# A change to a kernel

A Trainium2 kernel in Tile. Each change is traced through the code before it is run; then its result is given, and at the end why.

## The inputs

From the reference program:

~~~python
D_MODEL = 2048
BATCH = 1
SEQ = 256
DEPTH = 2
CHUNK = 64
HEAD_DIM = 128
A_Q_HEADS = 8
A_KV_HEADS = 2
A_WINDOW = 128
A_PREV_CHUNKS = A_WINDOW // CHUNK
B_HEADS = 4
B_QK_DIM = HEAD_DIM // 2
B_V_DIM = HEAD_DIM
B_QBLOCK = 128
C_HEADS = 4
C_PREV_CHUNKS = 8
REL_CLIP = 256
FFN_HIDDEN = int(math.ceil(8 * D_MODEL / 3 / 256)) * 256
ROPE_THETA = 10000.0
LN_EPS = 1e-5
DEEPNORM_ALPHA = (2 * DEPTH) ** 0.25
DEEPNORM_BETA = (8 * DEPTH) ** -0.25
NEG_INF = -1e30
A_Q_W = A_Q_HEADS * HEAD_DIM
A_KV_W = A_KV_HEADS * HEAD_DIM
B_QK_W = B_HEADS * 2 * B_QK_DIM
B_V_W = B_HEADS * B_V_DIM
C_W = C_HEADS * HEAD_DIM
IN_SPLITS = [A_Q_W, A_KV_W, A_KV_W, B_QK_W, B_QK_W, B_V_W, C_W, C_W, C_W]
V_SEGMENTS = (2, 5, 8)
IN_WIDTH = sum(IN_SPLITS)
IN_OFFSETS = [int(o) for o in np.cumsum(IN_SPLITS)[:-1]]
kernel_name = "hybrid_chunk_causal_gated_trunk"
_drawn_inputs = setup_inputs
def setup_inputs(seed: int = 0) -> dict:
    key = jax.random.key(seed)
    ks = jax.random.split(key, 24)
    f32 = jnp.float32
    col_scale = jnp.concatenate([
        jnp.full((w,), DEEPNORM_BETA if i in V_SEGMENTS else 1.0, f32) for i, w in enumerate(IN_SPLITS)])
    nrm = lambda k, shape: jax.random.normal(k, shape, f32)
    return {
        "x": nrm(ks[0], (BATCH, SEQ, D_MODEL)),
        "w_in": nrm(ks[1], (DEPTH, D_MODEL, IN_WIDTH)) * (D_MODEL ** -0.5) * col_scale,
        "sinks": nrm(ks[2], (DEPTH, A_Q_HEADS)) * 0.5,
        "lambda_q1": nrm(ks[3], (DEPTH, B_QK_DIM)) * 0.1,
        "lambda_k1": nrm(ks[4], (DEPTH, B_QK_DIM)) * 0.1,
        "lambda_q2": nrm(ks[5], (DEPTH, B_QK_DIM)) * 0.1,
        "lambda_k2": nrm(ks[6], (DEPTH, B_QK_DIM)) * 0.1,
        "diff_norm_g": 1.0 + 0.02 * nrm(ks[7], (DEPTH, B_V_DIM)),
        "rel_bias": nrm(ks[8], (DEPTH, C_HEADS, 2 * REL_CLIP + 1)) * 0.1,
        "w_br_a": nrm(ks[9], (DEPTH, A_Q_W, D_MODEL)) * (A_Q_W ** -0.5),
        "w_br_b": nrm(ks[10], (DEPTH, B_V_W, D_MODEL)) * (B_V_W ** -0.5),
        "w_br_c": nrm(ks[11], (DEPTH, C_W, D_MODEL)) * (C_W ** -0.5),
        "w_gate": nrm(ks[12], (DEPTH, D_MODEL, 3 * D_MODEL)) * (D_MODEL ** -0.5),
        "b_gate": nrm(ks[13], (DEPTH, 3 * D_MODEL)) * 0.02,
        "w_out": nrm(ks[14], (DEPTH, D_MODEL, D_MODEL)) * (D_MODEL ** -0.5) * DEEPNORM_BETA,
        "ln1_g": 1.0 + 0.02 * nrm(ks[15], (DEPTH, D_MODEL)),
        "ln1_b": 0.02 * nrm(ks[16], (DEPTH, D_MODEL)),
        "w_ffn_in": nrm(ks[17], (DEPTH, D_MODEL, 2 * FFN_HIDDEN)) * (D_MODEL ** -0.5),
        "w_ffn_out": nrm(ks[18], (DEPTH, FFN_HIDDEN, D_MODEL)) * (FFN_HIDDEN ** -0.5) * DEEPNORM_BETA,
        "ln2_g": 1.0 + 0.02 * nrm(ks[19], (DEPTH, D_MODEL)),
        "ln2_b": 0.02 * nrm(ks[20], (DEPTH, D_MODEL)),
    }
def setup_inputs(seed=0):
    import zlib
    import numpy as np
    out = dict(_drawn_inputs(seed))
    spreads = {}
    factors = {'sinks': 62.178,
     'lambda_q1': 3.452,
     'lambda_k1': 3.622,
     'lambda_q2': 4.016,
     'diff_norm_g': 8.0,
     'rel_bias': 42.672,
     'b_gate': 8.0}
    for name, (base, spread) in spreads.items():
        noise = np.random.default_rng([zlib.crc32(name.encode()), seed]).standard_normal(out[name].shape)
        drawn = base * np.exp(spread * noise) if base else spread * noise
        out[name] = __import__('jax').numpy.asarray(drawn.astype(out[name].dtype))
    for name, factor in factors.items():
        out[name] = (out[name] * factor).astype(out[name].dtype)
    return out
~~~

## The kernel

This version passes the check below.

~~~python
import math
from contextlib import ExitStack
import concourse.bass as bass
import concourse.tile as tile
from concourse import mybir
from concourse.masks import make_identity
from concourse._compat import with_exitstack
F32 = mybir.dt.float32
F32R = mybir.dt.float32r
AF = mybir.ActivationFunctionType
ALU = mybir.AluOpType
AX = mybir.AxisListType
P = 128
D = 2048
SEQ = 256
NT = SEQ // P
DEPTH = 2
NCH = 4
CW = 512
FFN = 5632
NFC = FFN // CW
AQ = 8
NHB, NHC = 4, 4
ALPHA = (2 * DEPTH) ** 0.25
EPS = 1e-5
NEG = -1e30
UK = 2
@with_exitstack
def trunk_kernel(ctx: ExitStack, tc: tile.TileContext, x, w_in, sinks, lq1, lk1, lq2, lk2, diff_g,
                 rel_bias, w_br_a, w_br_b, w_br_c, w_gate, b_gate, w_out, ln1_g, ln1_b,
                 w_ffn_in, w_ffn_out, ln2_g, ln2_b, cos_a, sin_a, cos_b, sin_b, out):
    nc = tc.nc
    PS = bass.MemoryType.PSUM
    const = ctx.enter_context(tc.tile_pool(name="const", bufs=1))
    wpool = ctx.enter_context(tc.tile_pool(name="w", bufs=1))
    act = ctx.enter_context(tc.tile_pool(name="act", bufs=1))
    scr = ctx.enter_context(tc.tile_pool(name="scr", bufs=1))
    psA = ctx.enter_context(tc.tile_pool(name="psA", bufs=4, space=PS))
    psX = ctx.enter_context(tc.tile_pool(name="psX", bufs=4, space=PS))
    def split(h, l, src, scale=None):
        if scale is None:
            nc.scalar.copy(h, src)
            nc.vector.tensor_sub(l, src, h.bitcast(F32))
        else:
            nc.scalar.activation(h, src, AF.Copy, scale=scale)
            nc.vector.scalar_tensor_tensor(out=l, in0=src, scalar=scale, in1=h.bitcast(F32),
                                           op0=ALU.mult, op1=ALU.subtract)
    def load_unit(src, k0, c0):
        raw = wpool.tile([P, UK, CW], F32, tag="raw", name="raw", bufs=5)
        h = wpool.tile([P, UK, CW], F32R, tag="wh", name="wh", bufs=6)
        l = wpool.tile([P, UK, CW], F32R, tag="wl", name="wl", bufs=6)
        nc.sync.dma_start(raw, src[k0 * P:(k0 + UK) * P, c0:c0 + CW].rearrange("(k p) n -> p k n", p=P))
        nc.scalar.copy(h, raw)
        nc.vector.tensor_sub(l, raw, h.bitcast(F32))
        return h, l
    side = []
    def pump():
        while side:
            try:
                return next(side[0])
            except StopIteration:
                side.pop(0)
    def drain():
        while side:
            pump()
    def gemm(src, kw0, nk, c0, lhs, tail=0):
        acc = [psA.tile([P, CW], F32, tag="acc", name="acc") for _ in range(NT)]
        def mm3(t, kt, w, j):
            (wh, wl), (ah, al) = w, lhs(kt, t)
            nc.tensor.matmul(acc[t], ah, wh[:, j, :], start=kt == 0, stop=False)
            nc.tensor.matmul(acc[t], ah, wl[:, j, :], start=False, stop=False)
            nc.tensor.matmul(acc[t], al, wh[:, j, :], start=False, stop=kt == nk - 1)
        for k in range(0, nk - tail, UK):
            lhs(k, 0)
            w = load_unit(src, kw0 + k, c0)
            for j in range(UK):
                for t in range(NT):
                    mm3(t, k + j, w, j)
            pump()
        ws = [(k, load_unit(src, kw0 + k, c0)) for k in range(nk - tail, nk, UK)]
        for t in range(NT):
            for k, w in ws:
                for j in range(UK):
                    mm3(t, k + j, w, j)
        return acc
    def tmp(name):
        return scr.tile([P, CW], F32, tag="tmp", name=name, bufs=6)
    def aux(name):
        return psX.tile([P, CW], F32, tag="aux", name=name)
    def bcast(vec, c0, name):
        t = scr.tile([P, CW], F32, tag="bc", name=name, bufs=4)
        nc.gpsimd.dma_start(t, vec[c0:c0 + CW].partition_broadcast(P))
        return t
    def transpose4(src, name):
        pt = aux(name)
        pv = pt.rearrange("p (a b) -> p a b", a=4)
        for i in range(4):
            nc.tensor.transpose(pv[:, i, :], src[:, i * P:(i + 1) * P], ident)
        return pv
    ident = const.tile([P, P], F32, name="ident")
    make_identity(nc, ident)
    xh = [[None] * NT for _ in range(NCH)]
    xl = [[None] * NT for _ in range(NCH)]
    def set_x(c, t, src):
        pv = transpose4(src, "xTp")
        xh[c][t] = act.tile([P, 4, P], F32R, tag=f"xh{c}{t}", name=f"xh{c}{t}")
        xl[c][t] = act.tile([P, 4, P], F32R, tag=f"xl{c}{t}", name=f"xl{c}{t}")
        split(xh[c][t], xl[c][t], pv)
    def x_lhs(kt, t):
        c = kt // 4
        if xh[c][t] is None:
            x0 = [tmp("x0") for _ in range(NT)]
            for u in range(NT):
                nc.sync.dma_start(x0[u], x[0, u * P:(u + 1) * P, c * CW:(c + 1) * CW])
            for u in range(NT):
                set_x(c, u, x0[u])
        return xh[c][t][:, kt % 4, :], xl[c][t][:, kt % 4, :]
    mask_a = const.tile([P, 3 * P], F32, name="mask_a")
    mask_b = const.tile([P, 3 * P], F32, name="mask_b")
    for m in (mask_a, mask_b):
        nc.gpsimd.memset(m, 0.0)
        nc.gpsimd.memset(m[0:64, 64:128], NEG)
        nc.gpsimd.memset(m[0:64, 320:384], NEG)
    nc.gpsimd.memset(mask_a[64:128, 128:192], NEG)
    mhalf = const.tile([P, 1], F32, name="mhalf")
    nc.gpsimd.memset(mhalf, -0.5)
    xdram = None
    for layer in range(DEPTH):
        lam_init = 0.8 - 0.6 * math.exp(-0.3 * layer)
        def head_slots(reg, i0, n):
            ts = [act.tile([P, CW], F32, tag=f"{reg}{i0 + i}", name=f"{reg}{i0 + i}") for i in range(n // 2)]
            return [t[:, j * SEQ:(j + 1) * SEQ] for t in ts for j in range(2)]
        def rope(src, cos, sin, nh, hd):
            half = hd // 2
            w = nh * hd
            sv = src.rearrange("p (h d) -> p h d", d=hd)
            m1, m2 = tmp("rope1"), tmp("rope2")
            a = m1[:, :w].rearrange("p (h d) -> p h d", d=hd)
            b = m2[:, :w].rearrange("p (h d) -> p h d", d=hd)
            nc.vector.tensor_mul(a, sv, cos.unsqueeze(1).broadcast_to([P, nh, hd]))
            nc.vector.tensor_mul(b[:, :, :half], sv[:, :, half:],
                                 sin[:, :half].unsqueeze(1).broadcast_to([P, nh, half]))
            nc.vector.tensor_mul(b[:, :, half:], sv[:, :, :half],
                                 sin[:, half:].unsqueeze(1).broadcast_to([P, nh, half]))
            nc.vector.tensor_add(m1[:, :w], m1[:, :w], m2[:, :w])
            return m1
        def qk_heads(acc, ncols, slots, kind):
            rs = []
            for t in range(NT):
                src = acc[t][:, :ncols]
                if kind == "a":
                    r = rope(src, ca[:, t, :], sa[:, t, :], ncols // P, P)
                elif kind == "b":
                    r = rope(src, cb[:, t, :], sb[:, t, :], ncols // 64, 64)
                else:
                    r = tmp("qk")
                    nc.scalar.copy(r[:, :ncols], src)
                rs.append(r)
            def heads():
                for t, r in enumerate(rs):
                    yield
                    pt = aux("qkT")
                    for i in range(ncols // P):
                        nc.tensor.transpose(pt[:, i * P:(i + 1) * P], r[:, i * P:(i + 1) * P], ident)
                    for i, s in enumerate(slots):
                        nc.scalar.copy(s[:, t * P:(t + 1) * P], pt[:, i * P:(i + 1) * P])
                yield
            side.append(heads())
        def v_heads(acc, col0, slots):
            for i, s in enumerate(slots):
                for t in range(NT):
                    nc.scalar.copy(s[:, t * P:(t + 1) * P], acc[t][:, col0 + i * P:col0 + (i + 1) * P])
        wi = w_in[layer]
        def exps(qs, ks, scale, bias, sk=None):
            e = scr.tile([P, 2, 3 * P], F32, tag="e", name="e", bufs=2)
            for m in range(2):
                ps = aux("s")
                nc.tensor.matmul(ps[:, 0:P], qs[m][:, 0:P], ks[m][:, 0:P], start=True, stop=True)
                nc.tensor.matmul(ps[:, P:3 * P], qs[m][:, P:SEQ], ks[m], start=True, stop=True)
                nc.vector.scalar_tensor_tensor(out=e[:, m, :], in0=ps[:, 0:3 * P], scalar=scale, in1=bias[m],
                                               op0=ALU.mult, op1=ALU.add)
            seg = [e[:, :, 0:P], e[:, :, P:3 * P]]
            nm = scr.tile([P, NT, 2], F32, tag="nm", name="nm", bufs=4)
            for t in range(NT):
                nc.vector.tensor_reduce(nm[:, t, :], seg[t], AX.X, ALU.max, negate=True)
            if sk is not None:
                nc.vector.tensor_tensor(nm, nm, nsink[:, sk].unsqueeze(1).broadcast_to([P, NT, 2]), ALU.min)
            sm = scr.tile([P, NT, 2], F32, tag="sm", name="sm", bufs=4)
            for t in range(NT):
                for m in range(2):
                    nc.scalar.activation(seg[t][:, m, :], seg[t][:, m, :], AF.Exp, bias=nm[:, t, m:m + 1],
                                         accum_out=sm[:, t, m:m + 1])
            if sk is not None:
                es = scr.tile([P, NT, 2], F32, tag="es", name="es", bufs=4)
                nc.vector.tensor_add(es, nm, sink[:, sk].unsqueeze(1).broadcast_to([P, NT, 2]))
                nc.scalar.activation(es, es, AF.Exp)
                nc.vector.tensor_add(sm, sm, es)
            rs = scr.tile([P, NT, 2], F32, tag="rc", name="rc", bufs=4)
            nc.vector.reciprocal(rs, sm)
            return seg, rs
        def wait(n):
            for _ in range(n):
                yield
        def transposed(seg, n):
            pT = scr.tile([P, 2, 3, P], F32, tag="pT", name="pT", bufs=2)
            for m in range(n):
                a = aux("pTp")
                nc.tensor.transpose(a[:, 0:P], seg[0][:, m, :], ident)
                for j in range(2):
                    nc.tensor.transpose(a[:, (1 + j) * P:(2 + j) * P], seg[1][:, m, j * P:(j + 1) * P], ident)
                nc.scalar.copy(pT[:, m, :, :], a[:, 0:3 * P].rearrange("p (j k) -> p j k", j=3))
            return pT
        def pv_heads(seg, rs, vs, yh, yl, i0):
            for t in range(NT):
                nc.vector.tensor_mul(seg[t], seg[t], rs[:, t, :].unsqueeze(2).broadcast_to([P, 2, P * (t + 1)]))
            yield from wait(3)
            pT = transposed(seg, 2)
            yield
            py = aux("y")
            yv = py.rearrange("p (m q) -> p m q", m=2)
            for m in range(2):
                v = vs[m].rearrange("p (t d) -> p t d", t=NT)
                nc.tensor.matmul(yv[:, m, 0:P], v[:, 0, :], pT[:, m, 0, :], start=True, stop=True)
                nc.tensor.matmul(yv[:, m, P:SEQ], v[:, 0, :], pT[:, m, 1, :], start=True, stop=False)
                nc.tensor.matmul(yv[:, m, P:SEQ], v[:, 1, :], pT[:, m, 2, :], start=False, stop=True)
            split(yh[:, i0:i0 + 2, :], yl[:, i0:i0 + 2, :], yv)
            yield
        def attn_a(h0, aq, ak, av, yh, yl):
            kv = h0 // 4
            seg, rs = exps([aq[h0], aq[h0 + 1]], [ak[kv]] * 2, P ** -0.5, [mask_a] * 2, slice(h0, h0 + 2))
            yield from pv_heads(seg, rs, [av[kv]] * 2, yh, yl, h0 % 4)
        def attn_c(h0, cq, ck, cv, yh, yl):
            seg, rs = exps([cq[h0], cq[h0 + 1]], [ck[h0], ck[h0 + 1]], P ** -0.5,
                           [relb[:, h0 + i, :] for i in range(2)])
            yield from pv_heads(seg, rs, [cv[h0], cv[h0 + 1]], yh, yl, h0)
        def attn_b(h, bq, bk, bv, yh, yl):
            seg, rs = exps([bq[h][0:64], bq[h][64:128]], [bk[h][0:64], bk[h][64:128]], 64 ** -0.5, [mask_b] * 2)
            nc.vector.tensor_scalar_mul(rs[:, :, 1], rs[:, :, 1], lam)
            for t in range(NT):
                nc.vector.tensor_scalar_mul(seg[t][:, 1, :], seg[t][:, 1, :], rs[:, t, 1:2])
                nc.vector.scalar_tensor_tensor(out=seg[t][:, 0, :], in0=seg[t][:, 0, :], scalar=rs[:, t, 0:1],
                                               in1=seg[t][:, 1, :], op0=ALU.mult, op1=ALU.subtract)
            yield from wait(3)
            pT = transposed(seg, 1)
            yield
            po = aux("o")
            ov = po[:, :SEQ].rearrange("p (t d) -> p t d", t=NT)
            v = bv[h].rearrange("p (t d) -> p t d", t=NT)
            nc.tensor.matmul(ov[:, 0, :], pT[:, 0, 0, :], v[:, 0, :], start=True, stop=True)
            nc.tensor.matmul(ov[:, 1, :], pT[:, 0, 1, :], v[:, 0, :], start=True, stop=False)
            nc.tensor.matmul(ov[:, 1, :], pT[:, 0, 2, :], v[:, 1, :], start=False, stop=True)
            ss = scr.tile([P, NT], F32, tag="ss", name="ss", bufs=4)
            o = tmp("osb")[:, :SEQ].rearrange("p (t d) -> p t d", t=NT)
            for t in range(NT):
                nc.scalar.activation(o[:, t, :], ov[:, t, :], AF.Square, accum_out=ss[:, t:t + 1])
            nc.vector.tensor_scalar(out=ss, in0=ss, scalar1=1.0 / P, scalar2=EPS, op0=ALU.mult, op1=ALU.add)
            rstd = scr.tile([P, NT], F32, tag="ors", name="ors", bufs=4)
            nc.gpsimd.tensor_tensor(rstd, ss, mhalf.broadcast_to([P, NT]), ALU.pow)
            for t in range(NT):
                nc.vector.tensor_scalar_mul(o[:, t, :], ov[:, t, :], rstd[:, t:t + 1])
            yield from wait(3)
            pt = aux("oT")
            for t in range(NT):
                nc.tensor.transpose(pt[:, t * P:(t + 1) * P], o[:, t, :], ident)
            split(yh[:, h, :], yl[:, h, :], pt[:, :SEQ], scale=gcol)
            yield
        def ychunk(i):
            return (act.tile([P, 4, SEQ], F32R, tag=f"rh{i}", name=f"rh{i}"),
                    act.tile([P, 4, SEQ], F32R, tag=f"rl{i}", name=f"rl{i}"))
        aq, ak, av = head_slots("fa", 0, 8), head_slots("fa", 4, 2), head_slots("fa", 5, 2)
        acc = gemm(wi, 0, 16, 1024, x_lhs)
        if layer == 0:
            ca = const.tile([P, NT, P], F32, name="ca")
            sa = const.tile([P, NT, P], F32, name="sa")
            cb = const.tile([P, NT, 64], F32, name="cb")
            sb = const.tile([P, NT, 64], F32, name="sb")
            for dst, src in ((ca, cos_a), (sa, sin_a), (cb, cos_b), (sb, sin_b)):
                nc.sync.dma_start(dst, src.rearrange("(t p) d -> p t d", p=P))
        sink = const.tile([P, AQ], F32, tag="sink", name="sink")
        nc.sync.dma_start(sink, sinks[layer].partition_broadcast(P))
        nsink = const.tile([P, AQ], F32, tag="nsink", name="nsink")
        nc.vector.tensor_scalar_mul(nsink, sink, -1.0)
        lv = const.tile([P, 4, 64], F32, tag="lv", name="lv")
        for i, v in enumerate((lq1, lk1, lq2, lk2)):
            nc.sync.dma_start(lv[:, i, :], v[layer].partition_broadcast(P))
        lp = const.tile([P, 2, 64], F32, tag="lp", name="lp")
        nc.vector.tensor_mul(lp, lv[:, 0::2, :], lv[:, 1::2, :])
        ls = const.tile([P, 2], F32, tag="ls", name="ls")
        nc.vector.tensor_reduce(ls, lp, AX.X, ALU.add)
        le = const.tile([P, 2], F32, tag="le", name="le")
        nc.scalar.activation(le, ls, AF.Exp)
        lam = const.tile([P, 1], F32, tag="lam", name="lam")
        nc.vector.tensor_sub(lam, le[:, 0:1], le[:, 1:2])
        nc.vector.tensor_scalar_add(lam, lam, lam_init)
        gcol = const.tile([P, 1], F32, tag="gcol", name="gcol")
        nc.sync.dma_start(gcol, diff_g[layer].rearrange("(p o) -> p o", o=1))
        nc.vector.tensor_scalar_mul(gcol, gcol, 1.0 - lam_init)
        relb = const.tile([P, NHC, 3 * P], F32, tag="relb", name="relb")
        for h in range(NHC):
            raw = tmp("hank")[:, :SEQ]
            row = rel_bias[layer, h]
            nc.sync.dma_start(raw, bass.AP(row.tensor, row.offset + 129, [[1, P], [1, SEQ]]))
            nc.vector.tensor_add(relb[:, h, 0:P], raw[:, 0:P][:, ::-1], mask_b[:, 0:P])
            nc.vector.tensor_add(relb[:, h, P:3 * P], raw[:, ::-1], mask_b[:, P:3 * P])
        qk_heads(acc, 256, ak, "a")
        v_heads(acc, 256, av)
        acc = gemm(wi, 0, 16, 0, x_lhs)
        qk_heads(acc, 512, aq[0:4], "a")
        y0 = ychunk(0)
        for h0 in (0, 2):
            side.append(attn_a(h0, aq, ak, av, *y0))
        acc = gemm(wi, 0, 16, 512, x_lhs)
        qk_heads(acc, 512, aq[4:8], "a")
        y1 = ychunk(1)
        for h0 in (4, 6):
            side.append(attn_a(h0, aq, ak, av, *y1))
        bk, bq, bv = head_slots("fb", 0, 4), head_slots("fb", 2, 4), head_slots("fb", 4, 4)
        qk_heads(gemm(wi, 0, 16, 2048, x_lhs), 512, bk, "b")
        v_heads(gemm(wi, 0, 16, 2560, x_lhs), 0, bv)
        drain()
        qk_heads(gemm(wi, 0, 16, 1536, x_lhs), 512, bq, "b")
        y2 = ychunk(2)
        for h in range(NHB):
            side.append(attn_b(h, bq, bk, bv, *y2))
        ck, cv, cq = head_slots("fa", 0, 4), head_slots("fa", 2, 4), head_slots("fa", 4, 4)
        qk_heads(gemm(wi, 0, 16, 3584, x_lhs), 512, ck, "c")
        v_heads(gemm(wi, 0, 16, 4096, x_lhs), 0, cv)
        qk_heads(gemm(wi, 0, 16, 3072, x_lhs), 512, cq, "c")
        y3 = ychunk(3)
        for h0 in (0, 2):
            side.append(attn_c(h0, cq, ck, cv, *y3))
        ys = [y0, y1, y2, y3]
        mix = [[None] * NT for _ in range(NCH)]
        mixT = [None] * NCH
        for b, (wbr, nk, y0i) in enumerate(((w_br_a, 8, 0), (w_br_b, 4, 2), (w_br_c, 4, 3))):
            def y_lhs(kt, t, y0i=y0i):
                yh, yl = ys[y0i + kt // 4]
                return yh[:, kt % 4, t * P:(t + 1) * P], yl[:, kt % 4, t * P:(t + 1) * P]
            for c in range(NCH):
                bg = bcast(b_gate[layer], b * D + c * CW, "bg")
                acc = gemm(w_gate[layer], 0, 16, b * D + c * CW, x_lhs)
                gs = []
                for t in range(NT):
                    g = tmp("gate")
                    nc.vector.tensor_add(g, acc[t], bg)
                    nc.scalar.activation(g, g, AF.Sigmoid)
                    gs.append(g)
                if b == 0 and c == 0:
                    drain()
                acc = gemm(wbr[layer], 0, nk, c * CW, y_lhs)
                for t in range(NT):
                    if b == 0:
                        mix[c][t] = act.tile([P, CW], F32, tag=f"fb{c * NT + t}", name=f"mix{c}{t}")
                        nc.vector.tensor_mul(mix[c][t], gs[t], acc[t])
                    else:
                        nc.vector.tensor_mul(gs[t], gs[t], acc[t])
                        nc.vector.tensor_add(mix[c][t], mix[c][t], gs[t])
                if b == 2:
                    mixT[c] = ychunk(c)
                    for t in range(NT):
                        pv = transpose4(mix[c][t], "mixTp")
                        s = slice(t * P, (t + 1) * P)
                        split(mixT[c][0][:, :, s], mixT[c][1][:, :, s], pv)
        def new_stats():
            return [scr.tile([P, NCH, 6], F32, tag="bst", name="bst", bufs=4) for _ in range(NT)]
        def norm_params(gv, bv_):
            def load(v, c, i):
                if i < 6:
                    t = act.tile([P, CW], F32, tag=f"fa{i}", name="lnp")
                else:
                    t = scr.tile([P, CW], F32, tag="bc", name="lnp", bufs=4)
                nc.gpsimd.dma_start(t, v[c * CW:(c + 1) * CW].partition_broadcast(P))
                return t
            return [(load(gv, c, 2 * c), load(bv_, c, 2 * c + 1)) for c in range(NCH)]
        def layer_norm(t, r, stats, params, finish):
            mv = scr.tile([P, 2], F32, tag="mv", name="mv", bufs=4)
            nc.vector.bn_aggr(mv, stats[t])
            rstd = scr.tile([P, 1], F32, tag="rstd", name="rstd", bufs=4)
            nc.vector.tensor_scalar_add(rstd, mv[:, 1:2], EPS)
            nc.gpsimd.tensor_tensor(rstd, rstd, mhalf, ALU.pow)
            for c in range(NCH):
                g, bb = params[c]
                nc.vector.scalar_tensor_tensor(out=r[c][t], in0=r[c][t], scalar=mv[:, 0:1], in1=g,
                                               op0=ALU.subtract, op1=ALU.mult)
                nc.vector.scalar_tensor_tensor(out=r[c][t], in0=r[c][t], scalar=rstd, in1=bb,
                                               op0=ALU.mult, op1=ALU.add)
                finish(c, t)
        def r_lhs(tiles):
            def f(kt, t):
                a, b = tiles[kt // 4]
                return a[:, kt % 4, t * P:(t + 1) * P], b[:, kt % 4, t * P:(t + 1) * P]
            return f
        r = [[None] * NT for _ in range(NCH)]
        stats = new_stats()
        lnp = norm_params(ln1_g[layer], ln1_b[layer])
        for c in range(NCH):
            xs = []
            for t in range(NT):
                xt = tmp("xres")
                s = x[0] if layer == 0 else xdram
                nc.gpsimd.dma_start(xt, s[t * P:(t + 1) * P, c * CW:(c + 1) * CW])
                xs.append(xt)
            acc = gemm(w_out[layer], 0, 16, c * CW, r_lhs(mixT), tail=8 if c == NCH - 1 else 0)
            for t in range(NT):
                r[c][t] = act.tile([P, CW], F32, tag=f"fb{c * NT + t}", name=f"r{c}{t}")
                nc.vector.scalar_tensor_tensor(out=r[c][t], in0=xs[t], scalar=ALPHA, in1=acc[t],
                                               op0=ALU.mult, op1=ALU.add)
                nc.vector.bn_stats(stats[t][:, c, :], r[c][t])
                if c == NCH - 1:
                    layer_norm(t, r, stats, lnp, lambda c, t: set_x(c, t, r[c][t]))
        if layer < DEPTH - 1:
            xdram = nc.dram_tensor(f"x_res{layer}", [SEQ, D], F32).ap()
            def finish(c, t):
                nc.gpsimd.dma_start(xdram[t * P:(t + 1) * P, c * CW:(c + 1) * CW], r[c][t])
                set_x(c, t, r[c][t])
        else:
            def finish(c, t):
                nc.sync.dma_start(out[0, t * P:(t + 1) * P, c * CW:(c + 1) * CW], r[c][t])
        groups = [range(0, 4), range(4, 8), range(8, NFC)]
        stats = new_stats()
        for gi, grp in enumerate(groups):
            hid = []
            for f in grp:
                accg = gemm(w_ffn_in[layer], 0, 16, f * CW, x_lhs)
                sg = []
                for t in range(NT):
                    s = tmp("sig")
                    nc.scalar.activation(s, accg[t], AF.Sigmoid)
                    nc.vector.tensor_mul(s, s, accg[t])
                    sg.append(s)
                accu = gemm(w_ffn_in[layer], 0, 16, FFN + f * CW, x_lhs)
                hc = ychunk(len(hid))
                for t in range(NT):
                    nc.vector.tensor_mul(sg[t], sg[t], accu[t])
                    pv = transpose4(sg[t], "hidTp")
                    s = slice(t * P, (t + 1) * P)
                    split(hc[0][:, :, s], hc[1][:, :, s], pv)
                hid.append(hc)
            last = gi == len(groups) - 1
            if last:
                lnp = norm_params(ln2_g[layer], ln2_b[layer])
            for c in range(NCH):
                acc = gemm(w_ffn_out[layer], 4 * grp[0], 4 * len(grp), c * CW, r_lhs(hid),
                           tail=(8 if layer < DEPTH - 1 else 12) if last and c == NCH - 1 else 0)
                for t in range(NT):
                    if gi == 0:
                        nc.vector.scalar_tensor_tensor(out=r[c][t], in0=r[c][t], scalar=ALPHA, in1=acc[t],
                                                       op0=ALU.mult, op1=ALU.add)
                    else:
                        nc.vector.tensor_add(r[c][t], r[c][t], acc[t])
                    if last:
                        nc.vector.bn_stats(stats[t][:, c, :], r[c][t])
                        if c == NCH - 1:
                            layer_norm(t, r, stats, lnp, finish)
_INS = ['x', 'w_in', 'sinks', 'lambda_q1', 'lambda_k1', 'lambda_q2', 'lambda_k2', 'diff_norm_g', 'rel_bias',
        'w_br_a', 'w_br_b', 'w_br_c', 'w_gate', 'b_gate', 'w_out', 'ln1_g', 'ln1_b',
        'w_ffn_in', 'w_ffn_out', 'ln2_g', 'ln2_b']
_OUTS = [((1, SEQ, D), 'float32')]
def _rope_tables(dim):
    import numpy as np
    f = np.float32
    pos = np.arange(SEQ, dtype=f)
    inv = f(1.0) / (f(10000.0) ** (np.arange(0, dim, 2, dtype=f) / f(dim)))
    ang = pos[:, None] * inv[None, :]
    cos, sin = np.cos(ang), np.sin(ang)
    return (np.concatenate([cos, cos], -1).astype(f), np.concatenate([-sin, sin], -1).astype(f))
def kernel(**inputs):
    import numpy as _np
    import concourse.bacc as _bacc
    import concourse.tile as _tile
    from concourse import mybir as _mybir
    from concourse.bass_utils import run_bass_kernel_spmd as _run
    nc = _bacc.Bacc("TRN2", target_bir_lowering=False, num_devices=1)
    arrays, args = {}, []
    data = [(name, _np.ascontiguousarray(inputs[name])) for name in _INS]
    for name, dim in (("rope_a", P), ("rope_b", 64)):
        cos, sin = _rope_tables(dim)
        data += [(name + "_cos", cos), (name + "_sin", sin)]
    for name, a in data:
        arrays[f"in_{name}_dram"] = a
        args.append(nc.dram_tensor(f"in_{name}_dram", a.shape, _mybir.dt.from_np(a.dtype), kind="ExternalInput").ap())
    for i, (shape, dtype) in enumerate(_OUTS):
        dt = _mybir.dt.from_np(_np.dtype(dtype))
        args.append(nc.dram_tensor(f"out_{i}_dram", shape, dt, kind="ExternalOutput").ap())
    with _tile.TileContext(nc) as tc:
        trunk_kernel(tc, *args)
    r = _run(nc, [arrays], core_ids=[0])
    got = tuple(r.results[0][f"out_{i}_dram"] for i in range(len(_OUTS)))
    return got[0]
~~~

## The check

Each version is built for the chip and then run in the instruction-level simulator with its race detector on. The run must end, and the outputs must be finite and agree with the reference within bounds. A version can fail by a data race, a semaphore race, a deadlock, NaN or inf, wrong values, a read of memory that it has not written, or a refusal by the build. The simulator fills memory that was never written with NaN and refuses most reads of bytes that still belong to an earlier tile. Tile gives a tile its slot at its first write; tiles of one tag take their slots in the order in which the code first writes them, while other ready work may be reordered; a deadlock over slots is found when the kernel is built. The race detector takes semaphore waits and drains, with what follows from them, as order. Queue order serves between TensorE's matmuls and transposes, except in the row-tile case below; on another engine it does not order a compute instruction's write after an earlier compute instruction's read, whatever the distance. It also counts as data races, when nothing orders them, two engines on one PSUM bank and 32-partition quadrant, reads included; two matmuls from different row tiles of one tiling mode into one bank and quadrant; and two Pool instructions in which different Q7 cores both read or both write the same 16 partitions, the cores being counted from each operand's start partition. A wait on an engine's compute instruction covers its earlier compute instructions. Most reads of SBUF or PSUM bytes last written under another tensor's name are refused, padding included.

## Change 1, to the kernel above

~~~diff
--- before.py
+++ after.py
@@ -45,14 +45,20 @@
             nc.scalar.activation(h, src, AF.Copy, scale=scale)
             nc.vector.scalar_tensor_tensor(out=l, in0=src, scalar=scale, in1=h.bitcast(F32),
                                            op0=ALU.mult, op1=ALU.subtract)
-    def load_unit(src, k0, c0):
+    def block(src, k0, c0):
+        return src[k0 * P:(k0 + UK) * P, c0:c0 + CW].rearrange("(k p) n -> p k n", p=P)
+    def load_raw(src, k0, c0):
         raw = wpool.tile([P, UK, CW], F32, tag="raw", name="raw", bufs=5)
+        nc.sync.dma_start(raw, block(src, k0, c0))
+        return raw
+    def split_unit(raw):
         h = wpool.tile([P, UK, CW], F32R, tag="wh", name="wh", bufs=6)
         l = wpool.tile([P, UK, CW], F32R, tag="wl", name="wl", bufs=6)
-        nc.sync.dma_start(raw, src[k0 * P:(k0 + UK) * P, c0:c0 + CW].rearrange("(k p) n -> p k n", p=P))
         nc.scalar.copy(h, raw)
         nc.vector.tensor_sub(l, raw, h.bitcast(F32))
         return h, l
+    def load_unit(src, k0, c0):
+        return split_unit(load_raw(src, k0, c0))
     side = []
     def pump():
         while side:
@@ -172,7 +178,8 @@
                     nc.scalar.copy(s[:, t * P:(t + 1) * P], acc[t][:, col0 + i * P:col0 + (i + 1) * P])
         wi = w_in[layer]
         def exps(qs, ks, scale, bias, sk=None):
-            e = scr.tile([P, 2, 3 * P], F32, tag="e", name="e", bufs=2)
+            att = scr.tile([P, 2, 2, 3 * P], F32, tag="att", name="att", bufs=2)
+            e, pT = att[:, 0], att[:, 1].rearrange("p m (j k) -> p m j k", j=3)
             for m in range(2):
                 ps = aux("s")
                 nc.tensor.matmul(ps[:, 0:P], qs[m][:, 0:P], ks[m][:, 0:P], start=True, stop=True)
@@ -197,24 +204,22 @@
                 nc.vector.tensor_add(sm, sm, es)
             rs = scr.tile([P, NT, 2], F32, tag="rc", name="rc", bufs=4)
             nc.vector.reciprocal(rs, sm)
-            return seg, rs
+            return seg, rs, pT
         def wait(n):
             for _ in range(n):
                 yield
-        def transposed(seg, n):
-            pT = scr.tile([P, 2, 3, P], F32, tag="pT", name="pT", bufs=2)
+        def transposed(seg, pT, n):
             for m in range(n):
                 a = aux("pTp")
                 nc.tensor.transpose(a[:, 0:P], seg[0][:, m, :], ident)
                 for j in range(2):
                     nc.tensor.transpose(a[:, (1 + j) * P:(2 + j) * P], seg[1][:, m, j * P:(j + 1) * P], ident)
                 nc.scalar.copy(pT[:, m, :, :], a[:, 0:3 * P].rearrange("p (j k) -> p j k", j=3))
-            return pT
-        def pv_heads(seg, rs, vs, yh, yl, i0):
+        def pv_heads(seg, rs, pT, vs, yh, yl, i0):
             for t in range(NT):
                 nc.vector.tensor_mul(seg[t], seg[t], rs[:, t, :].unsqueeze(2).broadcast_to([P, 2, P * (t + 1)]))
             yield from wait(3)
-            pT = transposed(seg, 2)
+            transposed(seg, pT, 2)
             yield
             py = aux("y")
             yv = py.rearrange("p (m q) -> p m q", m=2)
@@ -227,21 +232,21 @@
             yield
         def attn_a(h0, aq, ak, av, yh, yl):
             kv = h0 // 4
-            seg, rs = exps([aq[h0], aq[h0 + 1]], [ak[kv]] * 2, P ** -0.5, [mask_a] * 2, slice(h0, h0 + 2))
-            yield from pv_heads(seg, rs, [av[kv]] * 2, yh, yl, h0 % 4)
+            seg, rs, pT = exps([aq[h0], aq[h0 + 1]], [ak[kv]] * 2, P ** -0.5, [mask_a] * 2, slice(h0, h0 + 2))
+            yield from pv_heads(seg, rs, pT, [av[kv]] * 2, yh, yl, h0 % 4)
         def attn_c(h0, cq, ck, cv, yh, yl):
-            seg, rs = exps([cq[h0], cq[h0 + 1]], [ck[h0], ck[h0 + 1]], P ** -0.5,
+            seg, rs, pT = exps([cq[h0], cq[h0 + 1]], [ck[h0], ck[h0 + 1]], P ** -0.5,
                            [relb[:, h0 + i, :] for i in range(2)])
-            yield from pv_heads(seg, rs, [cv[h0], cv[h0 + 1]], yh, yl, h0)
+            yield from pv_heads(seg, rs, pT, [cv[h0], cv[h0 + 1]], yh, yl, h0)
         def attn_b(h, bq, bk, bv, yh, yl):
-            seg, rs = exps([bq[h][0:64], bq[h][64:128]], [bk[h][0:64], bk[h][64:128]], 64 ** -0.5, [mask_b] * 2)
+            seg, rs, pT = exps([bq[h][0:64], bq[h][64:128]], [bk[h][0:64], bk[h][64:128]], 64 ** -0.5, [mask_b] * 2)
             nc.vector.tensor_scalar_mul(rs[:, :, 1], rs[:, :, 1], lam)
             for t in range(NT):
                 nc.vector.tensor_scalar_mul(seg[t][:, 1, :], seg[t][:, 1, :], rs[:, t, 1:2])
                 nc.vector.scalar_tensor_tensor(out=seg[t][:, 0, :], in0=seg[t][:, 0, :], scalar=rs[:, t, 0:1],
                                                in1=seg[t][:, 1, :], op0=ALU.mult, op1=ALU.subtract)
             yield from wait(3)
-            pT = transposed(seg, 1)
+            transposed(seg, pT, 1)
             yield
             po = aux("o")
             ov = po[:, :SEQ].rearrange("p (t d) -> p t d", t=NT)
@@ -416,19 +421,127 @@
         else:
             def finish(c, t):
                 nc.sync.dma_start(out[0, t * P:(t + 1) * P, c * CW:(c + 1) * CW], r[c][t])
-        groups = [range(0, 4), range(4, 8), range(8, NFC)]
+        sums = {}
+        def sum_tile(i, name):
+            if i < 6:
+                return act.tile([P, 4, P], F32R, tag=f"fa{i}", name=name)
+            if i < 8:
+                i -= 6
+                if i == 0:
+                    sums["pair"] = const.tile([P, 2, 4, P], F32R, tag="relb", name=name)
+                return sums["pair"][:, i]
+            return scr.tile([P, 4, P], F32R, tag="bc", name=name, bufs=4)
+        def x_sums():
+            for c in range(NCH):
+                z = []
+                for t in range(NT):
+                    v = tmp("z").rearrange("p (k q) -> p k q", k=4)
+                    nc.vector.tensor_add(v, xh[c][t].bitcast(F32), xl[c][t].bitcast(F32))
+                    z.append(v)
+                if c % 2:
+                    nc.vector.tensor_sub(z[0], z[0], z[1])
+                    parts = [z[0]]
+                    i = 8 + c - 1
+                else:
+                    a11, a12, a21, a22 = (v[:, j:j + 2, :] for v in z for j in (0, 2))
+                    p, q = (tmp("zs").rearrange("p (k q) -> p k q", k=4) for _ in range(2))
+                    s1, s2, s3, s4 = p[:, 0:2], p[:, 2:4], q[:, 0:2], q[:, 2:4]
+                    nc.vector.tensor_sub(s1, a21, a22)
+                    nc.vector.tensor_sub(s3, a11, a21)
+                    nc.vector.tensor_sub(s2, a11, s1)
+                    nc.vector.tensor_sub(s4, a12, s2)
+                    parts = [p, q]
+                    i = 2 * c
+                yield
+                got = []
+                for v in parts:
+                    h, l = sum_tile(i, "sh"), sum_tile(i + 1, "sl")
+                    i += 2
+                    split(h, l, v)
+                    got.append((h, l))
+                sums[c] = got
+                yield
+        def pair_gemm(src, n1, n2):
+            bank = {}
+            for k in ("p3", "p7", "q5", "q4"):
+                bank[k] = psA.tile([P, CW], F32, tag="acc", name=k)
+            for k in ("p1", "p6", "p2"):
+                bank[k] = psX.tile([P, CW], F32, tag="aux", name=k)
+            todo = dict(p1=4, p2=12, p3=12, p6=4, p7=4, q4=12, q5=12)
+            begun = set()
+            def prod(k, lhs, w):
+                for j in range(UK):
+                    (ah, al), (wh, wl) = lhs(j), w
+                    nc.tensor.matmul(bank[k], ah, wh[:, j, :], start=k not in begun, stop=False)
+                    begun.add(k)
+                    nc.tensor.matmul(bank[k], ah, wl[:, j, :], start=False, stop=False)
+                    todo[k] -= 1
+                    nc.tensor.matmul(bank[k], al, wh[:, j, :], start=False, stop=todo[k] == 0)
+            def part(h, l, j0):
+                return lambda j: (h[:, j0 + j, :], l[:, j0 + j, :])
+            for i in range(2):
+                cs, cp = 2 * i, 2 * i + 1
+                k1, k2, kp = 4 * cs, 4 * cs + 2, 4 * cp
+                A = [[part(xh[cs][t], xl[cs][t], j) for j in (0, 2)] for t in range(NT)]
+                S = [part(h, l, j) for h, l in sums[cs] for j in (0, 2)]
+                s1, s2, s3, s4 = S
+                T = act.tile([P, UK, CW], F32, tag=("rh3", "rl3")[i], name="hub")
+                nc.sync.dma_start(T, block(src, k1, n2))
+                b22 = load_raw(src, k2, n2)
+                u0 = scr.tile([P, UK, CW], F32, tag="att", name="u0", bufs=2)
+                nc.vector.tensor_add(u0, T, b22)
+                prod("p7", s3, split_unit(u0))
+                def grow(kr, c0):
+                    nc.gpsimd.dma_start(T, block(src, kr, c0), accum_op=ALU.add)
+                def four(j0, c0, ks):
+                    w = load_unit(src, kp + j0, c0)
+                    for k, (h, l) in ks:
+                        prod(k, part(h, l, j0), w)
+                X = [(xh[cp][t], xl[cp][t]) for t in range(NT)]
+                N2 = (("q5", X[1]), ("p3", sums[cp][0]))
+                N1 = (("p2", X[0]), ("q4", X[1]))
+                grow(k1, n1)
+                four(0, n2, N2)
+                prod("p1", A[0][0], load_unit(src, k1, n1))
+                prod("q5", s1, split_unit(T))
+                grow(k2, n2)
+                four(2, n2, N2)
+                prod("p3", s4, split_unit(b22))
+                prod("p6", s2, split_unit(T))
+                grow(k2, n1)
+                four(0, n1, N1)
+                prod("p2", A[0][1], load_unit(src, k2, n1))
+                four(2, n1, N1)
+                prod("q4", A[1][1], split_unit(T))
+            p1, v, y, c22 = tmp("p1"), tmp("v"), tmp("y"), tmp("c22")
+            nc.scalar.copy(p1, bank["p1"])
+            nc.vector.tensor_sub(v, bank["p6"], p1)
+            nc.vector.tensor_sub(y, bank["p7"], v)
+            nc.vector.tensor_add(v, bank["q5"], v)
+            nc.vector.tensor_sub(c22, v, bank["p7"])
+            nc.vector.tensor_add(v, bank["p3"], v)
+            nc.vector.tensor_add(p1, bank["p2"], p1)
+            nc.vector.tensor_add(y, bank["q4"], y)
+            return [p1, y], [v, c22]
+        groups = [range(0, 3), range(3, 6), range(6, 9), range(9, NFC)]
         stats = new_stats()
+        side.append(x_sums())
         for gi, grp in enumerate(groups):
             hid = []
             for f in grp:
-                accg = gemm(w_ffn_in[layer], 0, 16, f * CW, x_lhs)
                 sg = []
+                if f == 0:
+                    accg = gemm(w_ffn_in[layer], 0, 16, f * CW, x_lhs)
+                else:
+                    drain()
+                    accg, accu = pair_gemm(w_ffn_in[layer], f * CW, FFN + f * CW)
                 for t in range(NT):
                     s = tmp("sig")
                     nc.scalar.activation(s, accg[t], AF.Sigmoid)
                     nc.vector.tensor_mul(s, s, accg[t])
                     sg.append(s)
-                accu = gemm(w_ffn_in[layer], 0, 16, FFN + f * CW, x_lhs)
+                if f == 0:
+                    accu = gemm(w_ffn_in[layer], 0, 16, FFN + f * CW, x_lhs)
                 hc = ychunk(len(hid))
                 for t in range(NT):
                     nc.vector.tensor_mul(sg[t], sg[t], accu[t])
~~~

### Trace

1. Hunks in order.
- H1: `load_unit` is split into `block`, `load_raw` (tag raw, bufs 5) and `split_unit` (wh, wl, bufs 6).
- H2: tags e and pT merge into tag att, [P,2,2,384] F32, bufs 2.
- H3, H4: `pT` is passed as a view of `att`.
- H5: adds `sum_tile` (tags fa0-5, relb, bc), `x_sums` (tmp), and `pair_gemm` (4 acc, 3 aux, T on rh3/rl3, u0 on att, accumulating DMAs). Groups become 3,3,3,2.
- H6: f>0 uses `pair_gemm`, f==0 keeps `gemm`.

2. H1-H4. The DMA, copy and subtract are the same. `e` is att[:,0] and `pT` is att[:,1], disjoint 3072-byte halves. `pump` runs only `side[0]`, so one att tile is live at a time. `attn_b` writes pT[:,0] and reads only m=0. Closed.

3. Space. att is 6144 B x 2, equal to e plus pT. u0 takes 4096 B of 6144. The fa and bc sums take 2048 B, the old size. `pair` takes 4096 B of relb's 6144. T takes 4096 B, equal to rh3. No growth.

4. `x_sums` algebra, per K block of 4 tiles. a11,a12 come from z[0], and a21,a22 from z[1]. s1=a21-a22, s3=a11-a21, s2=a11-s1, s4=a12-s2. Slots: c=0 uses i=0..3 (fa0-3). c=1 uses i=8,9 (bc). c=2 uses i=4,5,6,7 (fa4, fa5, pair[:,0], pair[:,1]). c=3 uses i=10,11 (bc). bc holds 4 of 4 slots, and its earlier holders, the `bg` tiles and the ln1 params, are finished. tmp: c=0 takes z, z, p, q, which is 4 of 6. It yields 8 times, once per pump of the first `gemm` (8 pumps), and `drain()` precedes `pair_gemm`. All sums are written before they are read.

5. `pair_gemm` algebra. B11=(k1,n1), B12=(k1,n2), B21=(k2,n1), B22=(k2,n2). T starts as B12.
- p7=(a11-a21)(B12+B22)
- q5=s1(B11+B12)
- p6=s2(B11+B12+B22)
- p3=s4·B22
- p1=a11·B11
- p2=a12·B21
- q4=a22(B11+B12+B22+B21)

With v=p6-p1: C11=p2+p1, which is correct.
C21=q4+p7-p6+p1. The B11 coefficient is a22-s2+a11=a21. B12: a22+a11-a21-s2=0. B22: 0. B21: a22. Correct.
C22=q5+p6-p1-p7. B11: s1+s2-a11=0. B12: a11-s3=a21. B22: s2-s3=a22. Correct.
C12=p3+q5+p6-p1. B12: a11. B22: s4+s2=a12. Correct.
Odd blocks: q5 gets X1·W2 and p3 gets (X0-X1)·W2, so C22 gains X1·W2 and C12 gains X0·W2. p2 gets X0·W1 and q4 gets X1·W1. All four outputs are exact in form.

6. Counts. Each `prod` subtracts 2. Per i, p1, p6 and p7 lose 2, for a total of 4. p2, p3, q4 and q5 lose 6, for a total of 12. This matches `todo`. Each product has its own PSUM tile, so each `start` clears only its own bank.

7. PSUM slots. acc has 4 of 4 and aux 3 of 4 live. All seven are read in the closing block, whose four tmp tiles need only earlier tmp tiles released. After return, p1, v, y, c22 and two sig tiles make 6 of 6 tmp slots. `transpose4` uses aux. Each closing VectorE op has one PSUM input. This fits exactly.

8. T and the accumulating DMAs. `grow` is issued from gpsimd; the Trainium skill, "DMA: Bandwidth & Descriptors", ties accumulation to that queue and warns that an accumulate must wait on any other access of the same bytes. Each `grow` writes tile T, so Tile draws edges from the load, from `tensor_add(u0, T, b22)` and from both `split_unit(T)` reads. The dtypes are F32 on both sides, so there is no cast. Groups hold at most 3 chunks, so hid uses rh0-2 and rh3/rl3 are free once mixT[3] is read.

9. Can `b22` starve tag raw (bufs 5)? Trip i=0 in code order:
- b22 is raw #1.
- `four(0,n2)` is #2, the p1 load is #3, and `four(2,n2)` is #4.
- `split_unit(b22)` then releases #1.
- #5, #6, #7 follow.

At most 4 are requested before the release, and #2-#4 free early. Slots come from a free pool. Even in strict rotation, #6 is the first to reuse b22's slot, and it comes after the split. No cycle. wh/wl tiles are consumed in order by TensorE.

10. Tag reuse across phases. `norm_params(ln2)` runs in the last group after the final `pair_gemm` (f=10), so fa0-5 and bc are released by then. The next layer's relb write follows the last read of `pair`. `sums` is rebuilt per layer. xh/xl are rewritten only in `finish`, after all reads. The down projection uses nk=12,12,12,8 with kw0=0,12,24,36, and 36+8=44=FFN/128.

11. The `tail` line is unchanged: `tail=(8 if layer < DEPTH - 1 else 12) if last and c == NCH - 1 else 0`. The last group was range(8,11), with nk=12. It is now range(9,11), with nk=8.
- Layer 0: tail=8, `range(0,0,2)` is empty, and `range(0,8,2)` gives 4 units. Fine.
- Layer 1, c=3: tail=12, so nk-tail=-4. The first loop is empty. `ws` covers k=-4,-2,0,2,4,6, six units in six wh slots.

12. Is k<0 refused or out of bounds? `load_unit(src, 36-4, c0)` reads rows 32·128 onward, which are valid weight rows of the previous group. `r_lhs(hid)` with kt=-4..-1 gives `tiles[-1]`, which is hid[1], and kt%4=0..3. These are written, live tiles. No index fails.

13. Which sum lands in PSUM? For each t, `mm3` runs kt=-4,-3,-2,-1 first with `start=kt == 0` false. kt=0 then has start=True on its first matmul, and kt=7 stops. The Trainium skill, "PSUM — Partial Sum Buffer", states that a matmul without `first_mm` adds where the bit is set and overwrites where it is clear, and that a `first_mm` matmul clears the bits of the whole bank and overwrites its output; matmuls complete in program order. The kt=0 output covers all 128 partitions and 512 columns. Whatever kt=-4..-1 left is discarded, and kt=0..7 give the right sum.

14. What do the first 12 matmuls per t touch? The first write of the fresh `acc[t]` tile has start=False. Its bank was last written in full by an earlier group, so the bits are set and the matmul adds onto data left by an earlier acc tile. The tile `acc[t]` has written nothing there yet. The simulator follows the written bits and refuses a read of bytes that belong to an earlier tile. The accumulation is such a read. Every other group in the kernel begins with start=True, so this access is new.

15. Precision. Operands stay split in high and low parts, and the added sums are fp32. Cancellation grows the error by a small factor only.

16. Weighing. Slots, space, algebra and DMA order close. The open item is layer 1, last group, c=3, where tail=12 exceeds nk=8. The final values survive through the start=True at kt=0 (step 13). The preceding matmuls accumulate onto bytes of an earlier tile on every schedule (step 14). The forecast is a refused read of another tile's PSUM data. A pass follows only if that accumulation is not counted as a read.

Verdict before the run: it reads memory that it has not written, or goes out of bounds (chance of passing: 42 in 100).

### Result

The version read memory that it had not written, or went out of bounds.

~~~text
RuntimeError: Attempt to read data for psum tensor acc_22023 (id: 579) accessed memory that's potentially conflicting with
  - acc_21867 (line 73, id: 575)
~~~

## Trying a fix

Steps 11 to 14 found it. `acc_22023` is the tile read, `acc_21867` the earlier one, declared on line 73, in `gemm`; ids 579 and 575 likely mark four acc slots. The `groups` line left `tail=12` above nk=8; a three-chunk last group restores nk=12.

~~~diff
--- before.py
+++ after.py
@@ -524,5 +524,5 @@
             nc.vector.tensor_add(y, bank["q4"], y)
             return [p1, y], [v, c22]
-        groups = [range(0, 3), range(3, 6), range(6, 9), range(9, NFC)]
+        groups = [range(0, 3), range(3, 6), range(6, 8), range(8, NFC)]
         stats = new_stats()
         side.append(x_sums())
~~~

The last group gives nk=12, so `tail=12` starts at k=0 with `start` true and six units fit six wh slots; `tail=8` leaves two earlier units. The groups cover 0 to 10 once with kw0=0, 12, 24, 32, and no group exceeds three chunks, so rh3 and rl3 stay free for T. No space total grows. What remains is a value bound or race that the refusal, late in layer 1, hid; that is a small risk. Chance of passing: 88 in 100.

The patched version passed the check.

The run confirms the cure for the simulator; the patched version was not run on a chip. The patch adds no wait, and no pair product or shared slot is given up: only the two-chunk group moves from fourth to third, and layer 1 keeps `tail=12`. `gemm` still accepts a `tail` above nk, so a shorter last group would fail again; the other printed tails fit. The id reading remains likely.

## Why change 1 failed

The deciding rule is the simulator's, seen in the message: a matmul with start false that adds onto bytes of an earlier PSUM tile counts as a read of them. By the Trainium skill, "PSUM — Partial Sum Buffer", such a matmul adds where the written-bit is set.

Before the change, `range(8, NFC)` gave nk=12, so `nk - tail` was 0 and the first matmul into each `acc[t]` had start true. The message names no instruction; the reader is likely the kt=-4 matmul.

By the same page, the kt=0 matmul clears the bank's bits and overwrites all 512 columns, so a chip would discard the stray sums; only the checker objects (not run on a chip).

The trace in hindsight. Steps 11 and 14 decided it. Step 14 asserted "The accumulation is such a read" without a printed rule; the message, with the pass after the stray matmuls were removed, settles that, and with it the doubt in step 16.

One statement in step 10 is false: "xh/xl are rewritten only in `finish`". `set_x` has three callers: `x_lhs`, the ln1 `layer_norm` lambda and the layer 0 `finish`. `x_lhs` writes only in layer 0 and the ln1 lambda in each layer, in both cases before that layer's `x_sums`, so the conclusion holds. Step 1 also counts six hunks; the diff prints five, and its H6 is the end of the fifth.

Step 15 was an unquantified estimate. The patched version keeps `x_sums` and `pair_gemm` unchanged, and its pass settles precision, slots and the ordering of the accumulating DMAs for the simulator only.

To carry over. When a change alters the K length passed to a matmul helper, recompute every unchanged constant tied to it, such as `tail` against `nk`, for each layer and for the last group. In a kernel that, like this one, does not set its PSUM tiles to zero first, confirm that the first matmul issued into each fresh PSUM tile has start true, since negative Python indices can stay in bounds.
